# A change to a kernel

A Trainium2 kernel in Tile. Each change is traced through the code before it is run; then its result is given, and at the end why.

## The inputs

From the reference program:

~~~python
D_MODEL = 2048
BATCH = 1
SEQ = 256
DEPTH = 2
SSM_WIDTH = D_MODEL // 2
SSM_GROUP = 16
SSM_GROUPS = SSM_WIDTH // SSM_GROUP
SSM_STATE = 64
ATTN_WIDTH = D_MODEL - SSM_WIDTH
HEAD_DIM = 64
ATTN_HEADS = ATTN_WIDTH // (2 * HEAD_DIM)
MIX_WIDTH = SSM_WIDTH + ATTN_WIDTH
IN_WIDTH = 2 * SSM_WIDTH + 4 * ATTN_WIDTH
ROPE_THETA = 10000.0
Q_BLOCK = 128
NORM_EPS = 1e-6
DT_MIN = 1e-3
DT_MAX = 1e-1
DEPTH_2 = 1
CHUNK = 64
PLE_DIM = 256
RW_HEADS = 16
RW_HEAD_DIM = 64
RW_WIDTH = RW_HEADS * RW_HEAD_DIM
RW_DECAY_LORA = 64
RW_A_LORA = 64
RW_GATE_LORA = 160
RW_GN_EPS = 64e-5
RW_COLS = 3 * RW_WIDTH + RW_DECAY_LORA + RW_A_LORA + RW_GATE_LORA
RW_SPLITS = (RW_WIDTH, 2 * RW_WIDTH, 3 * RW_WIDTH, 3 * RW_WIDTH + RW_DECAY_LORA, 3 * RW_WIDTH + RW_DECAY_LORA + RW_A_LORA)
MLA_HEADS = 8
MLA_Q_RANK = 512
MLA_KV_RANK = 512
MLA_NOPE = 128
MLA_ROPE = 64
MLA_V = 128
MLA_COLS = MLA_Q_RANK + MLA_KV_RANK + MLA_ROPE
ROPE_BASE = 10000.0
GATE_COLS = 2 * D_MODEL
D_FF = 5632
def setup_inputs(seed=0):
    out = dict(first_inputs(seed))
    for name, value in second_inputs(seed + 1).items():
        if name != "x":
            out[name + "_2"] = value
    return out
def setup_inputs(seed=0):
    import zlib
    import numpy as np
    out = dict(_drawn_inputs(seed))
    spreads = {}
    factors = {'norm_g': 6.398,
     'ssm_a_re': 64.0,
     'ssm_a_im': 58.544,
     'ssm_b_re': 64.0,
     'ssm_b_im': 64.0,
     'ssm_c_re': 64.0,
     'ssm_c_im': 64.0,
     'ssm_log_step': 64.0,
     'b_glu': 8.0,
     'lam_q1': 3.916,
     'lam_k1': 8.0,
     'lam_q2': 8.0,
     'sub_g': 8.0,
     'rw_w2_2': 28.853,
     'rw_lnx_w_2': 32.752,
     'rw_lnx_b_2': 34.368,
     'mla_q_norm_2': 8.0,
     'mla_kv_norm_2': 8.0,
     'post_mix_norm_2': 3.713,
     'pre_ffn_norm_2': 3.775,
     'conv_b_2': 3.839,
     'post_ffn_norm_2': 18.195,
     'ple_norm_2': 23.62,
     'rw_k_k_2': 3.755,
     'rw_k_a_2': 2.902,
     'rw_r_k_2': 2.995}
    for name, (base, spread) in spreads.items():
        noise = np.random.default_rng([zlib.crc32(name.encode()), seed]).standard_normal(out[name].shape)
        drawn = base * np.exp(spread * noise) if base else spread * noise
        out[name] = __import__('jax').numpy.asarray(drawn.astype(out[name].dtype))
    for name, factor in factors.items():
        out[name] = (out[name] * factor).astype(out[name].dtype)
    return out
~~~

## The kernel

This version passes the check below. Parts that the changes do not touch are left out, as marked.

~~~python
import math
from contextlib import ExitStack, nullcontext
import concourse.bass as bass
import concourse.tile as tile
from concourse import mybir
from concourse.masks import make_identity
F32 = mybir.dt.float32
F32R = mybir.dt.float32r
I32 = mybir.dt.int32
AF = mybir.ActivationFunctionType
ALU = mybir.AluOpType
AX = mybir.AxisListType
PSUM = bass.MemoryType.PSUM
D = 2048
S = 256
EPS = 1e-6
NEG = -1e30
KB = 2
class Net:
# ... lines 20 to 26 stand in the diff
        self.wraw = pool("wraw", b["raw"])
# ... lines 28 to 34 stand in the diff
        self.side = iter(())
        self.lanes = [[], [], []]
        self.due = self.side_due = 0.0
        self.side_rate = 0.0
        self.hist = []
    def big(self, name, dt=F32):
        pool, tag, bufs = self.slots
        return pool.tile([128, 2048], dt, tag=tag, name=name, bufs=bufs)
    def tmp(self, name, tag):
        return self.scope.tile([128, 1024], F32, tag=tag, name=name, bufs=1 if tag == "ta" else 2)
    def after(self, ins, other):
        self.tc.add_manual_dep(ins.ins, other.ins.name, mybir.DependencyInfo(
            mybir.DependencyClass.Sync, mybir.DependencyReason.DATA), reason="after")
        return ins
    def hold(self, ins, back=2):
        if self.hist:
            self.tc.add_manual_dep(ins.ins, self.hist[max(0, len(self.hist) - 1 - back)], mybir.DependencyInfo(
                mybir.DependencyClass.Sync, mybir.DependencyReason.DATA), reason="hold")
# ... lines 53 to 58 stand in the diff
        return self.small["th"].tile([128, 128], F32, tag="th", name=name)
    def ty(self, name, n):
        return self.small["ty"].tile([128, 16], F32, tag="ty", name=name)[:, :n]
    def ty2(self, name):
        return self.small["ty"].tile([128, 2, 2, 32], F32, tag="ty2", name=name, bufs=3)
    def thn(self, name, n):
        return self.th(name)[:, :n]
    def bank(self, name):
        return self.aux.tile([128, 512], F32, tag="aux", name=name)
    def tap(self, name, ap):
        if self.tap_fn is not None:
            self.tap_fn(self, name, ap)
    def copy(self, out, in_):
        self.flip ^= 1
        if self.flip:
            self.nc.scalar.copy(out, in_)
        else:
            self.nc.vector.tensor_copy(out, in_)
    def split(self, hi, lo, src):
        self.nc.scalar.copy(hi, src)
        self.nc.vector.tensor_sub(lo, src, hi)
    def vectors(self, pool, name, specs):
        nc = self.nc
        t = self.th("vecs")
# ... lines 83 to 86 left out
        ps = self.bank("vecs_ps")
# ... lines 88 to 105 left out
        while any(c is chain for lane in self.lanes for c in lane):
# ... lines 107 to 110 left out
    def rsqrt(self, dst, src, scale, eps, n):
        nc = self.nc
        v = (self.ty if n <= 16 else self.thn)("rs_v", n)
        t = (self.ty if n <= 16 else self.thn)("rs_t", n)
# ... lines 115 to 121 left out
    def sincos(self, sin, cos, cm1, ang, n, eng):
        nc = self.nc
        k = self.th("sc_k")[:, :n]
        t = self.th("sc_t")[:, :n]
# ... lines 126 to 142 left out
    def gemm(self, xh, xl, w, blocks, feat, evac, outer=False, pair=False, before=None, rate=1.0):
# ... lines 144 to 150 left out
        for bi, k0 in order:
            nw, src = blocks[bi]
            if bi not in pts:
                pts[bi] = [self.acc.tile([128, 512], F32, tag="acc", name="acc") for _ in range(2 if not feat or nw > 256 else 1)]
# ... lines 155 to 163 left out
    def product(self, xh, xl, kt, k0, nk, nw, src, feat, pts, fresh=False):
        nc = self.nc
        raw = self.wraw.tile([128, KB, 512], F32, tag="wraw", name="wraw")
        hi = self.whi.tile([128, KB, 512], F32R, tag="whi", name="whi")
        lo = self.wlo.tile([128, KB, 512], F32R, tag="wlo", name="wlo")
        src(self, raw, k0, nk)
# ... lines 170 to 173 left out
        nc.scalar.copy(hi[:, :nk, :nw], raw[:, :nk, :nw])
        nc.vector.tensor_sub(lo[:, :nk, :nw], raw[:, :nk, :nw], hi[:, :nk, :nw])
        if feat:
            fs = [slice(f * 128, min(nw, f * 128 + 128)) for f in range((nw + 127) // 128)]
            def mul(i, f, w, x, stop=False):
                o = pts[f // 2][:fs[f].stop - fs[f].start, (f % 2) * 256:(f % 2) * 256 + 256]
                first = k0 + i == 0 and f % 2 == 0 and w is hi and x is xh
                return nc.tensor.matmul(o, w[:, i, fs[f]], x[k0 + i], start=first, stop=stop, skip_group_check=True)
            if fresh:
                for i in range(nk):
                    for w in (hi, lo):
                        for f in range(len(fs)):
                            mul(i, f, w, xh)
                for i in range(nk):
                    for f in range(len(fs)):
                        mm = mul(i, f, hi, xl, k0 + i == kt - 1)
            else:
                for i in range(nk):
                    for f in range(len(fs)):
                        mul(i, f, hi, xh)
                        mul(i, f, hi, xl)
                        mm = mul(i, f, lo, xh, k0 + i == kt - 1)
        else:
            for i in range(nk):
                k = k0 + i
                st, sp = k == 0, k == kt - 1
                for t in range(2):
                    o = pts[t][:, :nw]
                    tsl = slice(t * 128, t * 128 + 128)
                    nc.tensor.matmul(o, xh[k][:, tsl], hi[:, i, :nw], start=st, stop=False)
                    nc.tensor.matmul(o, xh[k][:, tsl], lo[:, i, :nw], start=False, stop=False)
                    mm = nc.tensor.matmul(o, xl[k][:, tsl], hi[:, i, :nw], start=False, stop=sp)
        self.hist.append(mm.ins.name)
    @staticmethod
    def cols(w, c0, nw=512):
        def src(self, raw, k0, nk):
            self.nc.sync.dma_start(
                raw[:, :nk, :nw],
# ... lines 212 to 216 left out
    def setup(self):
        nc, cp, I = self.nc, self.cp, self.I
# ... lines 219 to 223 left out
        with self.tc.high_priority():
            self.v1 = self.vectors(cp, "v1", [("c", fr(I["c"]), 16), ("b_ada", fr(I["b_ada"]), 96)])
            c = self.v1["c"]
            th = self.th("cth")[:, :16]
            nc.scalar.activation(th, c, AF.Tanh, scale=0.5)
            nc.vector.tensor_scalar(c, c, 0.5, None, op0=ALU.mult)
            nc.vector.scalar_tensor_tensor(c, th, 1.0, c, op0=ALU.add, op1=ALU.mult)
    def rotations(self):
        nc, cp, I = self.nc, self.cp, self.I
# ... lines 233 to 239 left out
        ang = self.th("ang")[:].rearrange("p (a b) -> p a b", a=4)
# ... lines 241 to 246 left out
    def setup_first(self):
        nc, I = self.nc, self.I
        V = lambda nm: [self.cf.tile([128, 16], F32, name=f"{nm}{l}") for l in range(2)]
        self.scl, self.shf, self.gate = V("scl"), V("shf"), V("gate")
# ... lines 251 to 276 left out
        nc, I, cp = self.nc, self.I, self.cp
# ... lines 278 to 281 left out
    def late_vectors(self):
        nc, I, cp = self.nc, self.I, self.cp
# ... lines 284 to 286 left out
        t = self.th("dskip")
        nc.vector.memset(t[:], 0.0)
        nc.sync.dma_start(t[:64, 96:], I["ssm_d"].rearrange("l (P g) q -> (l P) (g q)", g=2))
        ps = self.bank("dskip_ps")
# ... lines 291 to 293 left out
    def mod_block(self, l, c0, gap, dst, rows_ps=None):
        nc = self.nc
        tag = "mod_acc2" if rows_ps is not None and c0 // 512 % 2 else "mod_acc"
        acc = self.cf.tile([128, 1024], F32, tag=tag, name="mod_acc")
        accs = [acc]
        if rows_ps is None:
            accs.append(self.cf.tile([128, 1024], F32, tag="mod_acc2", name="mod_acc2"))
        for k in range(16):
            raw = self.wraw.tile([128, KB, 512], F32, tag="wraw", name="wada")
            rows = self.I["w_ada"][l, k * 128:(k + 1) * 128, :]
            r = raw[:].rearrange("p j n -> p (j n)")
            with self.tc.high_priority() if l + c0 == 0 and k < 4 else nullcontext():
                if gap == D:
                    nc.sync.dma_start(raw[:], rows.rearrange("r (s f) -> r s f", f=D)[:, 0:2, c0:c0 + 512])
# ... lines 308 to 310 left out
            if rows_ps is not None and k in self.row_tiles:
                with self.tc.high_priority():
                    for j in range(2):
                        o = rows_ps + 32 * j
                        nc.tensor.matmul(self.rows[o:o + 32, :], self.c32[:, self.row_tiles.index(k), :], raw[:, j, :],
# ... lines 316 to 322 left out
            elif k == 0:
                nc.vector.tensor_scalar(acc[:], r, c, None, op0=ALU.mult)
            else:
                nc.vector.scalar_tensor_tensor(acc[:], r, c, acc[:], op0=ALU.mult, op1=ALU.add)
            yield
        if rows_ps is not None:
            for j in range(2):
                o = rows_ps + 32 * j
                ap = acc[o:o + 32, j * 512:j * 512 + 512]
                nc.vector.tensor_add(ap, ap, self.rows[o:o + 32, :])
            yield
        else:
            nc.gpsimd.tensor_add(accs[1][:], accs[1][:], acc[:])
            yield
            yield
        ps = self.bank("mod_ps")
# ... lines 339 to 348 left out
    def modulated(self, xh, xl, blocks, evac, before):
        pts = [[self.acc.tile([128, 512], F32, tag="acc", name="acc") for _ in range(2)] for _ in blocks]
# ... lines 351 to 376 left out
    def mod_side(self, l):
        self.gate_ready = False
        for h in range(2):
            yield from self.mod_block(l, 2 * D + h * 1024, 512,
                                      [self.gate[l][:, 8 * h + 4 * j:8 * h + 4 * j + 4] for j in range(2)])
# ... lines 382 to 392 left out
    def sums(self):
        return {"acc": None, "tail": []}
    def sum_add(self, s, sq, tail):
        if tail:
            s["tail"].append(sq)
        elif s["acc"] is None:
            s["acc"] = sq
        else:
            self.nc.gpsimd.tensor_add(s["acc"], s["acc"], sq)
    def sum_tokens(self, ps, sq, first, last):
        n = sq.shape[1] // 128
        for i in range(n):
            t = i % 2
            self.nc.tensor.matmul(ps[:, t * 64:t * 64 + 64], sq[:, i * 128:i * 128 + 128], self.ones[:, :64],
                                  start=first and i == 0, stop=last and i >= n - 2, skip_group_check=True)
    def fold(self, sq):
        self.nc.gpsimd.tensor_add(sq[:, :256], sq[:, :256], sq[:, 256:512])
        return sq[:, :256]
    def sum_matmul(self, s):
        ps = self.bank("sum_ps")
        parts = [self.fold(s["acc"])] + s["tail"]
# ... lines 414 to 416 left out
    def sum_end(self, s, scale, eps, name):
        r = self.ty(name, 2)
        self.rsqrt(r, self.sum_matmul(s), scale, eps, 2)
        return r
    def spread(self, r):
        nc = self.nc
        ps = self.bank("spread")
        for t in range(2):
            d = self.th("diag")
# ... lines 426 to 428 left out
    def norm_tile(self, hi, lo, x, R, g, sh):
        nc = self.nc
        f = self.t1("nf")
        nc.vector.scalar_tensor_tensor(f[:], x, g, R, op0=ALU.mult, op1=ALU.mult)
        if sh is None:
            nc.scalar.copy(hi, f[:])
            nc.vector.tensor_sub(lo, f[:], hi)
        else:
            nc.scalar.activation(hi, f[:], AF.Identity, bias=sh)
            nc.vector.scalar_tensor_tensor(lo, f[:], sh, hi, op0=ALU.add, op1=ALU.subtract)
    def gain_tile(self, hi, lo, x, g):
        self.nc.scalar.mul(hi, x, g)
        return self.nc.vector.scalar_tensor_tensor(lo, x, g, hi, op0=ALU.mult, op1=ALU.subtract)
    def rstd(self, x, name, n=D, eps=EPS):
        nc = self.nc
        ss = self.ty("ss", 2)
        for t in range(2):
            junk = self.big("junk") if n > 512 else self.t2("junk")
            nc.scalar.activation(junk[:, :n], x[t][:], AF.Square, accum_out=ss[:, t:t + 1])
        r = self.ty(name, 2)
        self.rsqrt(r, ss, 1.0 / n, eps, 2)
        return r
    def feat_pair(self, name, kt=16):
        hs, ls = [], []
        for p in range(0, kt, 8):
            h, lo = self.big(name + "h", F32R), self.big(name + "l", F32R)
            for i in range(min(8, kt - p)):
                hs.append(h[:, i * 256:i * 256 + 256])
                ls.append(lo[:, i * 256:i * 256 + 256])
# ... lines 458 to 462 left out
    def s5_scalars(self):
        nc, cp, I, eng = self.nc, self.cp, self.I, self.nc.gpsimd
# ... lines 465 to 482 left out
        ps = self.bank("s5_t")
# ... lines 484 to 487 left out
        re, im, x, th = (par[:, i, :] for i in range(4))
        T = lambda nm: sc(64)
        sin, cos, cm1 = T("s5sin"), T("s5cos"), T("s5cm1")
        self.sincos(sin, cos, cm1, th, n, eng)
# ... lines 492 to 511 left out
        t1, t2 = T("s5t1"), T("s5t2")
        def cmul(o_re, o_im, a_re, a_im, b_re, b_im):
            eng.tensor_mul(t1, a_re, b_re)
            eng.tensor_mul(t2, a_im, b_im)
            eng.tensor_sub(o_re, t1, t2)
            eng.tensor_mul(t1, a_re, b_im)
            eng.tensor_mul(t2, a_im, b_re)
            eng.tensor_add(o_im, t1, t2)
# ... lines 520 to 542 left out
    def s5_maps(self, l, out):
        nc, I = self.nc, self.I
# ... lines 545 to 562 left out
        for i, a in enumerate(("ssm_c_re", "ssm_c_im")):
            t = self.t2("s5c")[:].rearrange("p (b n) -> p b n", b=8)
# ... lines 565 to 573 left out
        for blk in range(8):
# ... lines 575 to 592 left out
            v0 = self.t1("s5v0")[:].rearrange("p (P i m) -> p P i m", P=4, i=2)
# ... lines 594 to 616 left out
    def s5_chain(self, l, uT, maps, hs, ls):
# ... lines 618 to 667 left out
        for grp in range(2):
# ... lines 669 to 671 left out
            for bb in range(4):
# ... lines 673 to 677 left out
                T = self.toep[blk % 2]
# ... lines 679 to 699 left out
    def rope(self, dst, src, which, t, n):
# ... lines 701 to 704 left out
        a = self.t1("ropea")[:].rearrange("p (n d) -> p n d", d=32)[:, :n]
        b = self.t1("ropeb")[:].rearrange("p (n d) -> p n d", d=32)[:, :n]
# ... lines 707 to 723 left out
    def diff_attention(self, qT, kT, v, nlam, sg, zd, hs, ls):
# ... lines 725 to 727 left out
        def scores(u):
# ... lines 729 to 731 left out
            mx = self.ty("da_mx", 4)
            p = self.t2("da_p")
# ... lines 734 to 743 left out
            rr = self.ty("da_r", 2)
            nc.vector.reciprocal(rr, mx[:, 2:4])
            nc.gpsimd.tensor_scalar(p[1], p[1], rr[:, 1:2], nlam[:, 0:1], op0=ALU.mult, op1=ALU.mult)
            nc.vector.scalar_tensor_tensor(p[0], p[0], rr[:, 0:1], p[1], op0=ALU.mult, op1=ALU.add)
            units[u] = p[0]
        def weights(u):
# ... lines 750 to 754 left out
            wT = self.t1("da_wT")
            nc.scalar.copy(wT[:, :n], tps[:, :n])
            units[u] = wT, tps
        def values(u):
            h, t = u // 2, u % 2
            wT, tps = units.pop(u)
            if u % 4 == 0:
                pairs[h // 2] = self.t2("da_y"), self.ty("da_ss", 4)
# ... lines 763 to 768 left out
            junk = self.th("da_j")
            nc.scalar.activation(junk[:], yk[:, a * 128:a * 128 + 128], AF.Square, accum_out=ss[:, a:a + 1])
        def gated(p):
            yk, ss = pairs.pop(p)
            r = self.ty("da_rs", 4)
# ... lines 774 to 776 left out
            za = self.t2("za")
# ... lines 778 to 801 left out
    def layer(self, l, xr, R, kept, maps):
        nc, I = self.nc, self.I
# ... lines 804 to 810 left out
        lv = self.t1("lv")[:].rearrange("p (a b) -> p a b", a=4)
# ... lines 812 to 822 left out
        scl, shf, gate = self.scl[l], self.shf[l], self.gate[l]
        def before(k0, nk):
            for k in range(k0, k0 + nk):
                self.norm_tile(xh[k], xl[k], self.xtile(xr, k), R, scl[:, k:k + 1], shf[:, k:k + 1])
        w = I["w_in"][l]
        uT_t = self.big("uT")
        uT = uT_t[:].rearrange("p (b r c) -> p b r c", b=8, r=4)
        def ev_u(bi, pts):
            for i in range(2):
                self.copy(uT[:, bi * 4 + i * 2:bi * 4 + i * 2 + 2],
                          pts[i][:].rearrange("p (b c r) -> p b r c", b=2, r=4))
        if l == 0:
            self.modulated(xh, xl, self.blocks(w, 0, 1024), ev_u, before)
            self.rotations()
            for h in range(2):
                self.hold(nc.sync.dma_start(kept[4 * h:4 * h + 4].rearrange("k p f -> p k f"), xr[h][:].rearrange("p (k f) -> p k f", k=4)), 0)
        else:
            self.gemm(xh, xl, w, self.blocks(w, 0, 1024), True, ev_u, before=before)
        self.side, self.side_rate = self.mod_side(l), 0.87 if l == 0 else 0.4
        self.finish(self.mapping)
        gh, gl = self.feat_pair("g", 8)
        chain = self.start(self.s5_chain(l, uT, maps, gh, gl))
        zd = self.dram.tile([2, 4, 128, 512], F32, name=f"z{l}")
# ... lines 846 to 852 stand in the diff
            return ev
        self.gemm(xh, xl, w, self.blocks(w, 1024, 2048), True, ev_z(0))
        self.gemm(xh, xl, w, self.blocks(w, 5120, 6144), True, ev_z(1))
        qT_t, kT_t, v_t = self.big("qT"), self.big("kT"), self.big("v")
        qT = qT_t[:].rearrange("p (h t) -> p h t", h=8)
        kT = kT_t[:].rearrange("p (h t) -> p h t", h=8)
        v = [v_t[:, :1024], v_t[:, 1024:]]
        def ev_qk(dst):
# ... lines 861 to 867 stand in the diff
            return ev
        def ev_v(bi, pts):
            for t in range(2):
                self.copy(v[t][:, bi * 512:bi * 512 + 512], pts[t][:])
        self.gemm(xh, xl, w, self.blocks(w, 2048, 3072), False, ev_qk(qT))
        self.gemm(xh, xl, w, self.blocks(w, 3072, 4096), False, ev_qk(kT))
        self.gemm(xh, xl, w, self.blocks(w, 4096, 5120), False, ev_v)
        self.finish(chain)
        ga = self.big("ga")
        ah, al = self.feat_pair("ya", 8)
        chain = self.start(self.diff_attention(qT, kT, v, nlam, sg[:, 0:1], zd[1], ah, al))
        yh, yl = self.feat_pair("ys", 8)
        wg = I["w_glu"][l]
        def ev_ga(bi, pts):
            for f in range(4):
                k = bi * 4 + f
                nc.scalar.activation(ga[:, k * 256:k * 256 + 256], pts[f // 2][:, (f % 2) * 256:(f % 2) * 256 + 256],
                                     AF.Identity, bias=bg[:, k:k + 1], scale=0.25)
        zst = self.big("zs")
        chunked = lambda k: zst[:, k * 256:k * 256 + 256].rearrange("p (c r) -> p r c", r=4)
        byrow = lambda k: ga[:, k * 256:k * 256 + 256].rearrange("p (r c) -> p r c", r=4)
        def ev_gb(bi, pts):
            for f in range(4):
# ... lines 891 to 894 left out
                self.split(yh[k], yl[k], zst[:, k * 256:k * 256 + 256])
        self.gemm(gh, gl, wg, self.blocks(wg, 0, 1024), True, ev_ga, rate=1.5)
        self.hold(nc.sync.dma_start(zst[:].rearrange("p (k f) -> p k f", k=4), zd[0].rearrange("k p f -> p k f")), 4)
        for k in range(8):
            nc.gpsimd.tensor_mul(chunked(k), chunked(k), byrow(k))
        self.gemm(gh, gl, wg, self.blocks(wg, 1024, 2048), True, ev_gb, rate=1.0)
        while not self.gate_ready:
            next(self.side)
        maps = []
        if l == 0:
            self.misc = self.big("misc")
            self.mapping = self.start(self.s5_maps(1, maps))
        sq = self.misc[:, 1024:] if l == 0 else self.big("sq")[:]
        wo = I["w_out"][l]
        def rows(c0):
            def src(self, raw, k0, nk):
                r0 = k0 * 128
                nc.sync.dma_start(raw[:, :nk, :], wo[r0:r0 + nk * 128, c0:c0 + 512].rearrange("(k p) f -> p k f", p=128))
            return 512, src
        new = [self.big(f"xn{t}") for t in range(2)]
        ss = [self.sums() for _ in range(l + 1)]
        keep = self.dram.tile([8, 128, 512], F32, name="xk") if l == 0 else None
# ... lines 917 to 923 stand in the diff
                    k, cs = 2 * p + a, slice(a * 256, a * 256 + 256)
                    nc.vector.scalar_tensor_tensor(out[:, cs], pts[i][:, cs], gate[:, k:k + 1], old[:, cs], op0=ALU.mult, op1=ALU.add)
                for n, s in enumerate(ss):
                    q = sq[:, n * 512:n * 512 + 512] if p == 0 else self.t2("sq")[:]
                    if n == 0:
                        nc.scalar.activation(q, out, AF.Square)
                    else:
                        for a in range(2):
                            cs = slice(a * 256, a * 256 + 256)
                            nc.scalar.activation(q[:, cs], out[:, cs], AF.Square, scale=self.v1["final_g"][:, 2 * p + a:2 * p + a + 1])
                    self.sum_add(s, q, l == 0 and p >= 6)
                if l == 0:
                    nc.sync.dma_start(keep[p], out)
        self.gemm(yh + ah, yl + al, wo, [rows(c) for c in range(0, D, 512)], True, ev_o, rate=1.1 if l == 0 else 1.2, pair=True,
                  before=lambda k0, nk: self.finish(chain) if k0 == 8 else None)
        for _ in self.side:
            pass
        if l == 0:
            self.step(6)
        return new, ss, keep, maps
    def first(self):
        nc, I = self.nc, self.I
# ... lines 946 to 957 left out
                    o, k = a * 256 + t * 128, 2 * p + a
                    nc.tensor.transpose(ps[:, o:o + 128], x[t][:, k * 128:k * 128 + 128], self.ident[:])
            self.copy(self.xpair(xr, p), ps[:])
        r = self.rstd(x, "r0")
        self.more_vectors()
        maps = []
        self.mapping = self.start(self.s5_maps(0, maps))
        for l in range(2):
            with self.tc.high_priority():
                R = self.spread(r)
                if l == 0:
                    Rs = self.misc[:, 1536:1792]
                    nc.vector.tensor_copy(Rs, R)
                    R = Rs
            xr, ss, kept, maps = self.layer(l, xr, R, kept, maps)
            if l == 0:
                with self.tc.high_priority():
                    r = self.sum_end(ss[0], 1.0 / D, EPS, "r1")
        return xr, ss
    def scaled(self, dst, ps, R):
        n, m = ps.shape[0], ps.shape[1] // 256
        v = lambda a: a.rearrange("p (a t) -> p a t", a=m)
# ... lines 980 to 986 stand in the diff
            nc.scalar.mul(di, zi, self.omu[:, F + i:F + i + 1])
            nc.vector.scalar_tensor_tensor(di[:, 1:], zi[:, :255], self.mu[:, F + i:F + i + 1], di[:, 1:],
                                           op0=ALU.mult, op1=ALU.add)
    def rw_setup(self):
        nc, I, cs = self.nc, self.I, self.cs
        fr = lambda a: a.rearrange("(k p) -> k p", p=128)
        names = ("rw_w0_2", "rw_a0_2", "rw_k_k_2", "rw_k_a_2", "rw_r_k_2", "rw_lnx_w_2", "rw_lnx_b_2")
        specs = [(n, I[n][0].rearrange("(k h) d -> k (h d)", h=2) if n == "rw_r_k_2" else fr(I[n][0]), 8) for n in names]
        specs += [(n, fr(I[n][0]), 4) for n in ("mla_q_norm_2", "mla_kv_norm_2")]
        self.rv = self.vectors(cs, "v3", specs + [("mu", fr(I["rw_mu_2"][0, :3328]), 26)])
        for n in ("rw_w0_2", "rw_a0_2", "rw_k_a_2"):
            nc.vector.tensor_scalar(self.rv[n], self.rv[n], 0.5, None, op0=ALU.mult)
        ka = cs.tile([128, 8], F32, name="rw_ka1")
        nc.vector.tensor_scalar(ka[:], self.rv["rw_k_a_2"], -1.0, 1.0, op0=ALU.mult, op1=ALU.add)
        self.rv["ka1"] = ka
        mu = self.mu = cs.tile([128, 27], F32, name="mu")
        nc.vector.memset(mu[:, 26:27], 0.0)
        nc.vector.tensor_copy(mu[:, :26], self.rv["mu"])
        t = self.th("mu_last")
        nc.sync.dma_start(t[:1, 64:96], I["rw_mu_2"][0:1, 3328:])
        nc.vector.memset(t[:1, :64], 0.0)
        ps = self.bank("mu_ps")
# ... lines 1009 to 1024 left out
    def rw_lora(self, xh, xl, w, before, norming):
# ... lines 1026 to 1030 left out
        def src(self, raw, k0, nk):
            rows = w[k0 * 128:(k0 + nk) * 128, :].rearrange("(k p) f -> p k f", p=128)
            for o, c, n in ((0, 3072, 256), (256, 4384, 64), (320, 3328, 32)):
                nc.sync.dma_start(raw[:, :nk, o:o + n], rows[:, :, c:c + n])
        def ev(bi, pts):
            self.finish(norming)
            self.shift_mix(wg, pts[0][:], 24)
            z, part = self.t1("ml_kf"), slice(64, 96)
# ... lines 1039 to 1046 left out
        def keys(kf):
# ... lines 1048 to 1050 left out
            x = self.t1("ml_kr")[:].rearrange("p (t n) -> p t n", t=2)
# ... lines 1052 to 1061 left out
    def rw_parts(self, at, vt):
        big = lambda name, n: self.cs.tile([128, n], F32, tag=name, name=name, bufs=2)[:]
        h = lambda i: at[:, i * 512:i * 512 + 512]
        return dict(
# ... lines 1066 to 1072 left out
    def rw_keys(self, u, at, v, lora, m):
# ... lines 1074 to 1085 left out
        sq = self.t2("rw_sq")
# ... lines 1087 to 1089 left out
        nc.scalar.activation(sq[:], fl(kkr), AF.Square)
        yield
        ps = self.bank("rw_ss")
        for i in range(2):
            nc.tensor.matmul(ps[:, i * 256:i * 256 + 256], bones, sq[:, i * 256:i * 256 + 256], start=True, stop=True)
# ... lines 1095 to 1106 left out
        for i in range(2):
            F = 2 * u + i
            L, a = self.t1("rw_L"), self.t1("rw_a")
# ... lines 1110 to 1113 left out
            eL = self.t2("rw_eL")[:, :260].rearrange("p (c t) -> p c t", c=4)
# ... lines 1115 to 1117 left out
            en = self.t1("rw_en")
            nc.scalar.activation(en[:], L[:], AF.Exp, scale=C0)
            km = self.t1("rw_m")
# ... lines 1121 to 1135 left out
        ps = self.bank("rw_vt")
# ... lines 1137 to 1160 left out
        bc = lambda a, n: a.unsqueeze(1).to_broadcast([a.shape[0], 4, n])
# ... lines 1162 to 1209 left out
        ps = self.bank("rw_in")
# ... lines 1211 to 1224 left out
    def rw_chunks(self, u, lora, m, oh, ol):
# ... lines 1226 to 1228 left out
        yt = self.t2("rw_y")
# ... lines 1230 to 1232 left out
        for c in range(4):
# ... lines 1234 to 1239 left out
            rp = self.th("rw_rp")
# ... lines 1241 to 1251 left out
            if c < 3:
# ... lines 1253 to 1256 left out
                new = self.th("rw_st")
# ... lines 1258 to 1274 left out
    def rw_out(self, u, lora, yt, vb, oh, ol):
# ... lines 1276 to 1280 left out
        mean, ss, rs = self.ty("gn_m", 8), self.ty("gn_s", 8), self.ty("gn_r", 8)
# ... lines 1282 to 1286 left out
        sq = self.t2("gn_q")
        nc.scalar.activation(sq[:], yt[:], AF.Square)
        yield
        nc.vector.tensor_reduce(ss, sq[:].rearrange("p (h v) -> p h v", h=8), AX.X, ALU.add)
# ... lines 1291 to 1294 left out
        ps, pg = self.bank("gn_t"), self.bank("gn_g")
        f = self.t2("gn_f")
        for i in range(2):
            F = 2 * u + i
            fs = slice(i * 256, i * 256 + 256)
            for t in range(2):
                nc.tensor.transpose(ps[:, i * 256 + t * 128:i * 256 + t * 128 + 128],
                                    yt[:, t * 256 + i * 128:t * 256 + i * 128 + 128], self.ident[:])
            nc.tensor.matmul(pg[:, fs], wl[:, 1024 + F * 128:1024 + F * 128 + 128], g0, start=True, stop=False)
            nc.tensor.matmul(pg[:, fs], self.g2b[:, F * 128:F * 128 + 128], g1, start=False, stop=True)
            nc.scalar.activation(f[:, fs], ps[:, fs], AF.Identity, bias=rv["rw_lnx_b_2"][:, F:F + 1], scale=rv["rw_lnx_w_2"][:, F:F + 1])
        pool.tensor_add(f[:], f[:], fl(vb))
        nc.vector.tensor_mul(f[:], f[:], pg[:])
        for i in range(2):
            self.split(oh[2 * u + i], ol[2 * u + i], f[:, i * 256:i * 256 + 256])
        yield
    def mla_input(self, xh, xl, w, i):
        nc = self.nc
        g = self.rv[("mla_q_norm_2", "mla_kv_norm_2")[i]]
        hl = self.big("mla_c", F32R)
        hs = [hl[:, i * 256:i * 256 + 256] for i in range(4)]
        ls = [hl[:, 1024 + i * 256:1024 + i * 256 + 256] for i in range(4)]
        def ev(bi, pts):
# ... lines 1318 to 1324 stand in the diff
            self.rsqrt(rs, ss, 1.0 / 512, EPS, 2)
            nc.vector.tensor_mul(rs, rs, self.r2)
            for t in range(2):
                x = self.t2("ml_x")
                nc.vector.tensor_scalar(x[:], pts[t][:], rs[:, t:t + 1], None, op0=ALU.mult)
                xn.append(x)
            out.append(self.start(turn(xn), 2))
        def turn(xn):
            yield
            yield
            for k0 in range(0, 4, 2):
                ps = self.bank("ml_t")
                for k in (k0, k0 + 1):
                    for t in range(2):
                        o = (k - k0) * 256 + t * 128
                        nc.tensor.transpose(ps[:, o:o + 128], xn[t][:, k * 128:k * 128 + 128], self.ident[:])
                for k in (k0, k0 + 1):
                    f = self.t1("ml_f")
                    nc.vector.tensor_scalar(f[:], ps[:, (k - k0) * 256:(k - k0) * 256 + 256], g[:, k:k + 1], None, op0=ALU.mult)
                    self.split(hs[k], ls[k], f[:])
                yield
        out = []
        self.gemm(xh, xl, w, [self.cols(w, 3360 + 512 * i)], False, ev, rate=1.0)
        return hs, ls, out[0]
    def mla_heads(self, ops):
        nc, I = self.nc, self.I
        def heads(w3, h0, nh, o, m):
            def src(self, raw, k0, nk):
                for i in range(nk):
                    nc.sync.dma_start(raw[:, i, :].rearrange("p (h m) -> p h m", h=nh),
                                      w3[(k0 + i) * 128:(k0 + i + 1) * 128, h0:h0 + nh, o:o + m])
            return nh * m, src
        wq = I["mla_w_q_up_2"][0].rearrange("k (h m) -> k h m", h=8)
        wkv = I["mla_w_kv_up_2"][0].rearrange("k (h m) -> k h m", h=8)
        qn, kn, vm = self.big("ml_qn"), self.big("ml_kn"), self.big("ml_v")
        qp = self.big("ml_qp")[:, :1024].rearrange("p (h t) -> p h t", h=4)
        def ev_feat(dst):
            def ev(bi, pts):
                for i in range(2):
                    o = (bi * 4 + i * 2) * 256
                    self.copy(dst[:, o:o + 512], pts[i][:])
            return ev
# ... lines 1367 to 1373 stand in the diff
        def ev_v(bi, pts):
            for t in range(2):
                self.copy(vm[:, t * 1024 + bi * 512:t * 1024 + bi * 512 + 512], pts[t][:])
        for op in ops:
            self.finish(op[2])
        qh, ql, _ = ops[0]
        kh, kl, _ = ops[1]
        self.gemm(qh, ql, None, [heads(wq, 0, 4, 0, 128), heads(wq, 4, 4, 0, 128)], True, ev_feat(qn), rate=1.0)
        self.gemm(qh, ql, None, [heads(wq, 0, 8, 128, 64)], False, ev_qp, rate=1.0)
        self.gemm(kh, kl, None, [heads(wkv, 0, 4, 0, 128), heads(wkv, 4, 4, 0, 128)], True, ev_feat(kn), rate=1.0)
        self.gemm(kh, kl, None, [heads(wkv, 0, 4, 128, 128), heads(wkv, 4, 4, 128, 128)], False, ev_v, rate=1.0)
        return qn, kn, vm, qp
    def mla_attention(self, qn, kn, vm, qp, hs, ls):
        nc, kp = self.nc, self.kp
        scale = 192 ** -0.5
        units, outs = {}, {}
        def scores(u):
            h, t = u // 2, u % 2
            rows = slice(64 * (h % 2), 64 * (h % 2) + 64)
            n = 128 * (t + 1)
            qs = slice(t * 128, t * 128 + 128)
            sp = self.bank("ml_s")
            nc.tensor.matmul(sp[:, :n], qn[:, h * 256 + t * 128:h * 256 + t * 128 + 128], kn[:, h * 256:h * 256 + n], start=True, stop=False)
            nc.tensor.matmul(sp[:, :n], qp[rows, h // 2, qs], kp[rows, :n], start=False, stop=True)
            p, mx = self.t1("ml_p")[:, :n], self.ty("ml_mx", 4)
# ... lines 1399 to 1404 left out
        def weights(u):
# ... lines 1406 to 1410 left out
            wT = self.t1("ml_wT")
            nc.scalar.copy(wT[:, :n], sp[:, 256:256 + n])
            units[u] = wT, sp
        def values(u):
            h, t = u // 2, u % 2
            wT, sp = units.pop(u)
            for b in range(t + 1):
                nc.tensor.matmul(sp[:, 0:128], vm[:, b * 1024 + h * 128:b * 1024 + h * 128 + 128], wT[:, b * 128:b * 128 + 128],
                                 start=b == 0, stop=b == t)
            self.split(hs[h][:, t * 128:t * 128 + 128], ls[h][:, t * 128:t * 128 + 128], sp[:, 0:128])
        for u in range(16 + 2):
            if u < 16:
                scores(u)
            if 0 <= u - 1 < 16:
                weights(u - 1)
            if 0 <= u - 2 < 16:
                values(u - 2)
            yield
    def product_sums(self, xh, xl, w, gain, tail=8):
        nc = self.nc
        y = [self.big(f"py{t}") for t in range(2)]
        acc = self.big("py_sq")
        s = self.sums()
# ... lines 1434 to 1440 stand in the diff
                for a in range(2):
                    cs = slice(a * 256, a * 256 + 256)
                    nc.vector.tensor_scalar(out[:, cs], pts[i][:, cs], gain[:, 2 * p + a:2 * p + a + 1], None, op0=ALU.mult)
        self.gemm(xh, xl, w, self.blocks(w, 0, D), True, ev)
        return y, s
    def ffn_vectors(self):
        I = self.I
        fr = lambda a: a.rearrange("(k p) -> k p", p=128)
        cw = self.cw = self.fs.tile([128, 4, 88], F32, name="convw")
        for i in range(4):
            v = self.vectors(self.fs, f"cv{i}", [("v", fr(I["conv_w_2"][0, i] if i < 3 else I["conv_b_2"][0]), 88)])
            self.nc.vector.tensor_copy(cw[:, i, :], v["v"])
    def ffn(self, uh, ul, before, R):
        nc, I, cw = self.nc, self.I, self.cw
        w = I["w_up_2"][0]
        fh, fl = self.feat_pair("ff", 40)
        t = self.big("ffx", F32R)
        fh += [t[:, i * 256:i * 256 + 256] for i in range(4)]
        fl += [t[:, 1024 + i * 256:1280 + i * 256] for i in range(4)]
        gt = {}
        def conv(dst, ps, f):
            nc.scalar.activation(dst, ps, AF.Identity, bias=cw[:, 3, f:f + 1], scale=cw[:, 2, f:f + 1])
            nc.vector.scalar_tensor_tensor(dst[:, 1:], ps[:, :255], cw[:, 1, f:f + 1], dst[:, 1:], op0=ALU.mult, op1=ALU.add)
            nc.vector.scalar_tensor_tensor(dst[:, 2:], ps[:, :254], cw[:, 0, f:f + 1], dst[:, 2:], op0=ALU.mult, op1=ALU.add)
        def ev(bi, pts):
            self.finish(self.norming)
            j, val = bi // 2, bi % 2
            for i in range(2):
                g = self.t2("ffg") if not val else None
                z = self.fs.tile([128, 512], F32, tag="fz", name="fz", bufs=2)[:]
                self.scaled(z, pts[i][:], R)
                for a in range(2):
# ... lines 1473 to 1478 left out
                    else:
                        y = self.t1("ffv")
# ... lines 1481 to 1486 left out
        self.gemm(uh, ul, w, bl, True, ev, before=before)
# ... lines 1488 to 1498 left out
        ps = self.bank("pT")
# ... lines 1500 to 1504 left out
    def embed(self):
        nc, I = self.nc, self.I
        hs, ls = self.emb
        ed = self.dram.tile([256, D], F32, name="ed")
        def ev(bi, pts):
            for t in range(2):
                e = self.t2("e")
# ... lines 1512 to 1516 left out
    def mixers(self, xr, ss):
        nc, I, w = self.nc, self.I, self.I["w_in_2"][0]
        gain = self.ty("gain2", 16)
# ... lines 1520 to 1527 left out
        def norms():
            for _ in range(2):
                yield
            ps = [self.sum_matmul(s) for s in ss]
            yield
            w = self.ty("rw", 4)
            nc.vector.tensor_scalar(w[:, 0:2], ps[0], 1.0 / D, EPS, op0=ALU.mult, op1=ALU.add)
            nc.vector.tensor_scalar(w[:, 2:4], ps[1], 1.0 / D, None, op0=ALU.mult)
            nc.vector.scalar_tensor_tensor(w[:, 2:4], w[:, 0:2], EPS, w[:, 2:4], op0=ALU.mult, op1=ALU.add)
            self.rsqrt(v[:], w, 1.0, 0.0, 4)
            yield
            for dst, r in ((self.R2, v[:, 2:4]), (self.R1, v[:, 0:2])):
                nc.scalar.copy(dst[:], self.spread(r))
        norming = self.start(norms())
        kept = self.dram.tile([8, 128, 512], F32, name="xm")
        def keep():
            Rs = self.R1
            for p in range(8):
                out = self.xpair(xr, p)
                for a in range(2):
                    k, cs = 2 * p + a, slice(a * 256, a * 256 + 256)
                    nc.vector.scalar_tensor_tensor(out[:, cs], out[:, cs], self.v1["final_g"][:, k:k + 1], Rs[:], op0=ALU.mult, op1=ALU.mult)
                nc.sync.dma_start(kept[p], out)
                yield
        self.rw_setup()
        gd = self.dram.tile([16, 128, 512], F32, name="gd")
# ... lines 1554 to 1560 stand in the diff
            self.gemm(xh, xl, w, [self.cols(w, 4448 + 512 * b) for b in bl], True, ev, rate=1.0)
        at, vt = {}, {}
        def rk(u):
            def src(self, raw, k0, nk):
                for a in range(2):
                    c = a * 1024 + u * 256
                    nc.sync.dma_start(raw[:, :nk, a * 256:a * 256 + 256],
                                      w[k0 * 128:(k0 + nk) * 128, c:c + 256].rearrange("(k p) f -> p k f", p=128))
            at[u] = self.big("rw_a")
            def ev(bi, pts):
                for a in range(2):
                    self.shift_mix(at[u][:, a * 512:a * 512 + 512], pts[a][:], 8 * a + 2 * u)
            self.gemm(xh, xl, w, [(512, src)], True, ev, rate=1.0)
        def vv(u):
            t = self.big("rw_v")
            vt[u] = vt[u + 1] = t
            def ev(bi, pts):
                for i in range(2):
                    self.shift_mix(t[:, i * 512:i * 512 + 512], pts[i][:], 16 + 2 * u + 2 * i)
            self.gemm(xh, xl, w, [self.cols(w, 2048 + u * 256)], True, ev, rate=1.0)
        rh, rl = self.feat_pair("yr", 8)
        self.start(keep())
# ... lines 1583 to 1592 left out
        gates(0, 1)
        rk(1)
        self.start(unit(1))
        gates(2)
        vv(2)
        rk(2)
        self.start(unit(2))
        gates(3, 4)
        rk(3)
        a3 = self.start(unit(3))
        gates(5)
        ops = [self.mla_input(xh, xl, w, 0)]
        gates(6)
        ops.append(self.mla_input(xh, xl, w, 1))
        gates(7)
        heads = self.mla_heads(ops)
        while any(self.lanes):
            self.step()
        mh, ml = self.feat_pair("ym", 8)
        chain = self.start(self.mla_attention(*heads, mh, ml))
        mix = [self.big(f"mix{t}") for t in range(2)]
        oh, ol = self.feat_pair("mix")
        def ev_b(which):
# ... lines 1616 to 1622 stand in the diff
                        nc.vector.scalar_tensor_tensor(m, g[:], 1.0, pts[i][:], op0=ALU.add, op1=ALU.mult)
                    else:
                        nc.vector.scalar_tensor_tensor(g[:], g[:], 1.0, pts[i][:], op0=ALU.add, op1=ALU.mult)
                        nc.gpsimd.tensor_add(m, m, g[:])
                        for a in range(2):
                            k, cs = 2 * p + a, slice(a * 256, a * 256 + 256)
                            nc.scalar.mul(oh[k], m[:, cs], 0.5)
                            nc.vector.scalar_tensor_tensor(ol[k], m[:, cs], 0.5, oh[k], op0=ALU.mult, op1=ALU.subtract)
            return ev
        for which, (a, b, n) in enumerate(((rh, rl, "w_branch_rw_2"), (mh, ml, "w_branch_mla_2"))):
            if which:
                self.finish(chain)
            self.gemm(a, b, I[n][0], self.blocks(I[n][0], 0, D), True, ev_b(which), rate=1.25)
        for k in range(8):
            self.tap(f"yr_{k}", rh[k])
            self.tap(f"ym_{k}", mh[k])
        self.start(self.embed_input())
        return *self.product_sums(oh, ol, I["w_out_2"][0], self.gains["post_mix_norm_2"]), kept
    def second(self, xr, ss):
        nc, I = self.nc, self.I
        with self.tc.tile_pool(name="cs", bufs=1) as self.cs:
            self.scope = self.cs
            y, s, kept = self.mixers(xr, ss)
        with self.tc.tile_pool(name="fs", bufs=1) as self.fs:
# ... lines 1647 to 1657 left out
            old = self.fetch(kept, "xm")
# ... lines 1659 to 1661 left out
            s8, fx = self.slots, (self.fs, "fx", 4)
            self.slots = fx
            uh, ul = self.feat_pair("uf")
            self.slots = s8
            g = self.gains["pre_ffn_norm_2"]
            sums, sqs = self.bank("sum_ps"), {}
            def pair(p):
                h = self.xpair(y, p)
                if p == 0:
                    with self.tc.high_priority():
                        for k in range(2):
                            x = self.xtile(y, k)
                            nc.vector.tensor_mul(x, x, self.Rp)
                            nc.vector.tensor_add(x, x, self.xtile(old, k))
                            self.head = self.gain_tile(uh[k], ul[k], x, g[:, k:k + 1])
                else:
# ... lines 1678 to 1682 left out
                    nc.gpsimd.tensor_add(h, h, self.xpair(old, p))
                    for k in range(2 * p, 2 * p + 2):
                        self.gain_tile(uh[k], ul[k], self.xtile(y, k), g[:, k:k + 1])
                sq = self.t2("sq")
                nc.scalar.activation(sq[:], h, AF.Square)
                sqs[p] = self.fold(sq)
# ... lines 1689 to 1698 left out
            def norm_ffn():
                yield
                self.sum_tokens(sums, sqs[7], False, True)
                r = self.ty("rf", 2)
# ... lines 1703 to 1708 left out
            self.slots = s8
# ... lines 1710 to 1722 left out
            def before(k0, nk):
                p = k0 // 2
                h = self.xpair(y, p)
                old = self.t2("xold")
                self.hold(nc.sync.dma_start(old[:], kf[p]))
                for a in range(2):
                    k, cs = k0 + a, slice(a * 256, a * 256 + 256)
                    nc.vector.tensor_mul(h[:, cs], h[:, cs], R)
                    nc.gpsimd.tensor_add(h[:, cs], h[:, cs], old[:, cs])
# ... lines 1732 to 1737 left out
            ss = [self.ty("ess", 8) for _ in range(2)]
            n = 256
            bl = [(c, 512) for c in range(0, D - 512, 512)] + [(D - 512, n), (D - 256, n)]
            def gated(bi, t, ps, e, th):
                c0, n = bl[bi]
                cs = slice(c0, c0 + n)
                nc.scalar.activation(th[:, :n], ps[:, :n], AF.Tanh, scale=0.5)
                nc.vector.scalar_tensor_tensor(e[:, :n], th[:, :n], 1.0, e[:, :n], op0=ALU.add, op1=ALU.mult)
                nc.scalar.activation(th[:, :n], e[:, :n], AF.Square, accum_out=ss[t][:, bi:bi + 1])
                (nc.gpsimd if n < 512 else nc.vector).tensor_mul(y4[t][:, cs], e[:, :n], gb[:, cs])
            def embedded(bi, t):
                c0, n = bl[bi]
                e = self.t2("e")
                self.hold(nc.sync.dma_start(e[:, :n], self.ed[t * 128:(t + 1) * 128, c0:c0 + n]))
                return e
            def ev(bi, pts):
                for t in range(2):
                    gated(bi, t, pts[t], embedded(bi, t), self.t2("eth"))
# ... lines 1756 to 1760 left out
            for slots in (s8, fx):
# ... lines 1762 to 1764 left out
            self.slots = s8
# ... lines 1766 to 1773 left out
            def finish(t):
                gated(len(bl) - 1, t, pts[t], es[t], self.t2("eth"))
                r, s1 = self.ty("er", 1), self.ty("es1", 1)
# ... lines 1777 to 1786 left out
            pts = [self.acc.tile([128, 512], F32, tag="acc", name="acc") for _ in range(2)]
            for k0 in range(0, 16, 4):
                raw = self.wraw.tile([128, KB, 512], F32, tag="wraw", name="wraw")
                r = raw[:].rearrange("p a b -> p (a b)")
# ... lines 1791 to 1830 left out
def build(tc, I, out, tap=None):
# ... lines 1832 to 1834 left out
def kernel(**inputs):
# ... lines 1836 to 1840 left out
    for name, a in [(n, np.ascontiguousarray(inputs[n])) for n in _INS] + list(constants().items()):
        arrays[f"in_{name}"] = a
        aps[name] = nc.dram_tensor(f"in_{name}", a.shape, mybir.dt.from_np(a.dtype), kind="ExternalInput").ap()
# ... lines 1844 to 1848 left out
~~~

## The check

Each version is built for the chip and then run in the instruction-level simulator with its race detector on. The run must end, and the outputs must be finite and agree with the reference within bounds. A version can fail by a data race, a semaphore race, a deadlock, NaN or inf, wrong values, a read of memory that it has not written, or a refusal by the build. The simulator fills memory that was never written with NaN and refuses most reads of bytes that still belong to an earlier tile. Tile gives a tile its slot at its first write; tiles of one tag take their slots in the order in which the code first writes them, while other ready work may be reordered; a deadlock over slots is found when the kernel is built.

## Change 1, to the kernel above

~~~diff
--- before.py
+++ after.py
@@ -20,7 +20,7 @@
     def __init__(self, ctx, tc, I, out, tap=None, bufs=None):
         self.ctx, self.tc, self.nc, self.I, self.out = ctx, tc, tc.nc, I, out
         self.tap_fn = tap
-        b = dict(raw=4, hi=3, lo=3, s8=11, acc=4, aux=4, t2=5, t1=6, th=5, ty=16)
+        b = dict(raw=4, hi=3, lo=3, s8=11, acc=4, aux=4, t2=4, te=2, t1=4, th=5, ty=16)
         b.update(bufs or {})
         pool = lambda n, k, **kw: ctx.enter_context(tc.tile_pool(name=n, bufs=k, **kw))
         self.cp = pool("cp", 1)
@@ -28,7 +28,7 @@
         self.whi = pool("whi", b["hi"])
         self.wlo = pool("wlo", b["lo"])
         self.slots = (pool("s8", b["s8"]), "s8", b["s8"])
-        self.small = {k: pool(k, b[k]) for k in ("t2", "t1", "th", "ty")}
+        self.small = {k: pool(k, b[k]) for k in ("t2", "te", "t1", "th", "ty")}
         self.acc = pool("acc", b["acc"], space=PSUM)
         self.aux = pool("aux", b["aux"], space=PSUM)
         self.flip = 0
@@ -53,6 +53,8 @@
         return ins
     def t2(self, name):
         return self.small["t2"].tile([128, 512], F32, tag="t2", name=name)
+    def te(self, name):
+        return self.small["te"].tile([128, 512], F32, tag="te", name=name)
     def t1(self, name):
         return self.small["t1"].tile([128, 256], F32, tag="t1", name=name)
     def th(self, name):
@@ -846,7 +848,7 @@
         def ev_z(which):
             def ev(bi, pts):
                 for i in range(2):
-                    th, z = self.t2("th"), self.t2("z")
+                    th, z = self.te("th"), self.te("z")
                     nc.scalar.activation(th[:], pts[i][:], AF.Tanh, scale=0.5)
                     nc.vector.scalar_tensor_tensor(z[:], th[:], 1.0, pts[i][:], op0=ALU.add, op1=ALU.mult)
                     nc.sync.dma_start(zd[which, bi * 2 + i], z[:])
@@ -861,7 +863,7 @@
             def ev(bi, pts):
                 rt = []
                 for t in range(2):
-                    rr = self.t2("roped")
+                    rr = self.te("roped")
                     self.rope(rr[:].rearrange("p (n d) -> p n d", d=64), pts[t][:].rearrange("p (n d) -> p n d", d=64), 0, t, 8)
                     rt.append(rr[:])
                 self.to_feat(dst[:, bi * 4:bi * 4 + 4, :], rt, 4)
@@ -917,7 +919,7 @@
         def ev_o(bi, pts):
             for i in range(2):
                 p = bi * 2 + i
-                old = self.t2("xold")
+                old = self.te("xold")
                 self.hold(nc.sync.dma_start(old[:], kept[p]), 4)
                 out = self.xpair(new, p)
                 for a in range(2):
@@ -980,7 +982,7 @@
         return self.nc.vector.tensor_mul(v(dst), v(ps), R[:n].unsqueeze(1).to_broadcast([n, m, 256]))
     def shift_mix(self, dst, ps, F):
         nc = self.nc
-        z = self.t2("z")[:, :ps.shape[1]]
+        z = self.te("z")[:, :ps.shape[1]]
         self.scaled(z, ps, self.R2)
         for i in range(ps.shape[1] // 256):
             zi, di = z[:, i * 256:i * 256 + 256], dst[:, i * 256:i * 256 + 256]
@@ -1318,7 +1320,7 @@
             ss, rs = self.ty("ml_s", 2), self.ty("ml_r", 2)
             xn = []
             for t in range(2):
-                junk = self.t2("ml_j")
+                junk = self.te("ml_j")
                 nc.scalar.activation(junk[:], pts[t][:], AF.Square, accum_out=ss[:, t:t + 1])
             for _ in range(2):
                 nc.vector.tensor_mul(ss, ss, self.r2)
@@ -1367,7 +1369,7 @@
         def ev_qp(bi, pts):
             rt = []
             for t in range(2):
-                rr = self.t2("roped")
+                rr = self.te("roped")
                 self.rope(rr[:].rearrange("p (n d) -> p n d", d=64), pts[t][:].rearrange("p (n d) -> p n d", d=64), 1, t, 8)
                 rt.append(rr[:])
             self.to_feat(qp, rt, 4)
@@ -1434,7 +1436,7 @@
         def ev(bi, pts):
             for i in range(2):
                 p = bi * 2 + i
-                q = acc[:, :512] if p == 0 else self.t2("sq")[:]
+                q = acc[:, :512] if p == 0 else self.te("sq")[:]
                 nc.scalar.activation(q, pts[i][:], AF.Square)
                 self.sum_add(s, q, p >= tail)
                 out = self.xpair(y, p)
@@ -1554,7 +1556,7 @@
         def gates(*bl):
             def ev(bi, pts):
                 for i in range(2):
-                    g = self.t2("gate")
+                    g = self.te("gate")
                     self.scaled(g[:], pts[i][:], self.R2)
                     nc.scalar.activation(g[:], g[:], AF.Tanh, scale=0.5)
                     nc.sync.dma_start(gd[bl[bi] * 2 + i], g[:])
@@ -1616,7 +1618,7 @@
             def ev(bi, pts):
                 for i in range(2):
                     p = bi * 2 + i
-                    g = self.t2("gate")
+                    g = self.te("gate")
                     self.hold(nc.sync.dma_start(g[:], gd[which * 8 + p]))
                     m = self.xpair(mix, p)
                     if which == 0:
~~~

### Trace

1. The hunks, in order.
   - Constants: `t2=5` becomes `t2=4`, a new `te=2` appears, `t1=6` becomes `t1=4`.
   - `self.small` gains a pool "te".
   - A new method `te` returns `[128, 512]` F32 with tag "te".
   - `ev_z`: `th` and `z` move from t2 to te.
   - `ev_qk`: `roped` moves to te.
   - `ev_o`: `xold` moves to te.
   - `shift_mix`: `z` moves to te.
   - `mla_input`: `ml_j` moves to te; `ml_x` stays in t2.
   - `ev_qp`: `roped` moves to te.
   - `product_sums`: `sq` for p > 0 moves to te.
   - `gates` and `ev_b`: `gate` moves to te.
   No PSUM pool, semaphore, shape or index changes.

2. Names and space. `b["te"]` exists before `self.small` is built from the key list, so `self.te` has a pool. A t2 or te tile is 512 × 4 = 2048 bytes per partition, and a t1 tile is 1024. Before: 5 × 2048 + 6 × 1024 = 16384. After: 4 × 2048 + 2 × 2048 + 4 × 1024 = 16384. The total is equal to the byte, and 2048 and 1024 are whole multiples of 32, so padding does not differ. All moved tiles stay in SBUF with the same dtype, so every operand stays legal for ACT, DVE, GpSimd and DMA. The question becomes whether any pool now holds more live tiles than slots, with the release depending on the blocked tile.

3. `ev_z`. One trip i takes th and z. `z` is written from `th[:]` and `pts[i]`, so both slots are needed together, and there are two. On i=1, `th` waits for th0's reader, the `scalar_tensor_tensor` of z0, which needs nothing newer. The second z waits for either th's release or the `dma_start(zd[...], z[:])`. Neither depends on it. Last trip (bi=1, i=1): same. This costs overlap only.

4. `ev_qk` and `ev_qp`. `rt` collects t=0 and t=1, then `to_feat(..., rt, 4)` reads both. That is exactly two te tiles live. Could something else in te sit between them? Inside the loop only `rope` runs, and it takes `ropea` and `ropeb` from t1. The main thread's te users are evacuation functions, which run one after another; the side chains (`s5_*`, `diff_attention`, `rw_*`, `turn`, `keys`, `mla_attention`) print only t2, t1, th and ty. The next block's first roped waits for `to_feat` of the previous block, already issued earlier in code. The pool is full but not over-full.

5. `ev_o`. `old = self.te("xold")` is one tile per p, read by the two `scalar_tensor_tensor` of that p. The load carries `self.hold(..., 4)`, which makes it wait on a matmul already in `hist`, so its edge points backward. p=0, 1 fill the slots; p=2 waits for p=0's reads. Its `sq` tiles remain in t2: for l=0, p=6 and 7 go into `s["tail"]` and stay until `sum_matmul`. Two of four t2 slots are held then. The mapping chain's `s5c` is its other printed t2 user, and its readers are in that chain itself. For l=1 each p takes two `sq`, consumed by `tensor_add` (the condition `l == 0 and p >= 6` is false). Enough slots.

6. `product_sums`. The worry is `p >= tail` keeping te tiles. The mixers call uses the default `tail=8`, with p running 0 to 7, so nothing is held and each q is freed by the GpSimd add. Another call's tail is in the left-out lines and is not guessed. Even a held tail of two, p=6 and 7, fills te exactly, and no later te request follows inside the function.

7. `shift_mix`, `gates`, `ev_b`, `ml_j`. `z` in `shift_mix` lives through the ACT multiply and the DVE add on `dst`; one tile per call. `gate` in `gates` ends with its DMA to `gd`; p+2 waits for that DMA. In `ev_b`, g is loaded with a backward hold, then read by DVE, or by DVE and GpSimd; one tile per (bi, i). `ml_j` is a junk output with the accumulator in `ss`, and nothing reads it. Tile orders each reuse against those accesses, including DMA completion, so slot reuse raises no unordered access.

8. t1 with four slots. Is there a site needing five at once?
   - `rw_keys` takes `rw_L`, `rw_a`, `rw_en`, `rw_m` per i: four. `en` is `Exp` of L; `km` is the fourth. Trip i=1 needs L again, after trip i=0's reads, which do not depend on it.
   - `keys(kf)`: `ml_kf` with `ml_kr` and, if it calls `rope`, `ropea` and `ropeb`: four.
   - `mla_attention`: order p0, p1, wT0, p2, wT1, ... with wT0 read by `values(0)`. A middle trip u=8 touches p8, wT7, and wT6 being consumed: three or four. The copy into wT reads `sp`, not p, and p(u-1) feeds that `sp`, so old tiles retire without newer t1.
   - `diff_attention`: one `da_wT` per unit.
   Does `ml_kf`, held by a generator, combine with L, a and en to block km while kr queues behind km? That needs L still live after `en`; the printed consumer is the Exp into en, and the rest is left out. Nothing printed makes L outlive km's write.

9. t2 with four slots. `diff_attention` holds da_p for two units, one da_y per four units and one za: 2 + 1 + 1 = 4, and da_p of unit u-1 frees through `weights`, which needs no t2. `mla_input` holds two `ml_x` until `turn`, while a unit chain holds `rw_y` and asks for `gn_q`, then `gn_f`: 2 + 1 + 1 = 4, with gn_q read by the reduce before gn_f is filled. Could both `mla_input` pairs be held, giving 2 + 2 + 1? `gates(6)` lies between; a full gemm steps the chains there, and `turn` has only four yields. If the second pair arrived early it would wait on `turn` of the first, whose work needs aux, t1 and the `mla_c` tile, but no t2. An aux bank queued behind a stalled `gn_t` would be the bad case; the stepping lines are left out, and printed rates give no support for it.

10. More of t2. `ffn` holds two `ffg` between block 2j and 2j+1; `self.finish(self.norming)` at the head of `ev` puts the read of `sqs[7]` in code before them. The last stage holds two `es` and one or two `eth`: four at most. These fit.

11. Weighing. The riskiest new access is the pair of `roped` tiles in the two-slot te pool, closed by `to_feat(dst[:, bi * 4:bi * 4 + 4, :], rt, 4)` reading both before any further te request. t2 also lost the tenants that moved. The t1 and t2 concurrency during the recurrent units leaves a residual chance of a slot deadlock. Values are untouched. The forecast is a pass.

Verdict before the run: it passes the check (chance of passing: 77 in 100).

### Result

The version passed the check.

## Why change 1 passed

A near version deadlocked:

~~~text
DeadlockException: Deadlock detected!
Tile da_p_5062 (needed by I-5065, InstCustomDveAnt from kernel.py::741) is waiting for a slot of tag 't2' of pool 't2' (bufs=3); all of that tag's slots are held by da_y_4791, da_y_5002, za_5024.
Tile whi_5915 (needed by I-5921, InstTensorCopy from kernel.py::176) is waiting for a slot of tag 'whi' (without tag= or offset=, a tile's tag is its name) of pool 'whi' (bufs=3); all of that tag's slots are held by whi_5773, whi_5826, whi_5870.
[cut]
~~~

From that version to this one:

~~~diff
--- before.py
+++ after.py
@@ -21,5 +21,5 @@
         self.ctx, self.tc, self.nc, self.I, self.out = ctx, tc, tc.nc, I, out
         self.tap_fn = tap
-        b = dict(raw=4, hi=3, lo=3, s8=11, acc=4, aux=4, t2=3, te=3, t1=4, th=5, ty=16)
+        b = dict(raw=4, hi=3, lo=3, s8=11, acc=4, aux=4, t2=4, te=2, t1=4, th=5, ty=16)
         b.update(bufs or {})
         pool = lambda n, k, **kw: ctx.enter_context(tc.tile_pool(name=n, bufs=k, **kw))
~~~

The place that the message names is the t2 pool during `diff_attention`. In the near version's run, with `t2=3, te=3`, all three t2 slots were held by `da_y_4791`, `da_y_5002` and `za_5024`, while `da_p_5062` waited for one; `whi_5915` also waited behind `whi_5773`, `whi_5826` and `whi_5870`.

So two `da_y` tiles live at once: `pairs[h // 2] = self.t2("da_y"), self.ty("da_ss", 4)` opens the next pair while `yk, ss = pairs.pop(p)` of the previous one is still being gated with `za`. Two `da_y`, one `za` and one `da_p` make four.

The only differing line is the constants line. `t2=4, te=2` gives `da_p` the fourth slot, so the attention chain moves on. How `da_p` and the `whi` tiles are tied is not shown; the message is cut.

The two te slots suffice because the widest printed use, `rt` in `ev_qk` and `ev_qp`, needs two tiles, read by `to_feat` before the next request. The rule, that a tag with every slot held blocks the next first write, comes from the message.

On a chip. No chip run of this version is shown, and a pass in the simulator leaves that open.

The trace in hindsight. Steps 9 and 4 carried the forecast: four t2 slots for attention, two te slots for `rt`. Step 9 is false in its make-up: "da_p for two units, one da_y per four units and one za: 2 + 1 + 1 = 4". The message shows two `da_y` and one `za` held with one `da_p` asked for: 2 + 1 + 1, the same sum by other tiles. Two `da_p` beside them would make five; the pass shows that four slots do not lock, whatever the peak. Two small steps are also false. In step 3 the second `z` cannot wait for "either th's release": the first `th`'s slot goes to the second `th`, which is read by the very instruction that writes that `z`, so only the first `z`'s DMA can free a slot for it. In step 5 not "each p" takes two `sq` for l=1: at p=0 `q` is a slice of the big `sq` tile and takes no t2 slot. Step 9 on the stepping lines, step 8 on `rw_L` and step 6 on the other `product_sums` call rested on left-out lines; the pass settles their deadlock doubts for the build.

To carry over. When a Tile pool is split or shrunk, count for each side chain the tiles live across its software-pipelined stages whose release depends on the tile being requested, including a new accumulating tile opened before the old one is consumed, and require one slot more for the requested tile.
